# A change to a kernel

A Trainium2 kernel in Tile. Each change is traced through the code before it is run; then its result is given, and at the end why.

## The inputs

From the reference program:

~~~python
D_MODEL = 1024
BATCH = 1
SEQ = 512
DEPTH = 2
N_A_LAYERS = DEPTH // 2
N_B_LAYERS = DEPTH - N_A_LAYERS
EPS = 1e-6
NEG_INF = -1e30
GDN_QK_HEADS = 8
GDN_V_HEADS = 16
GDN_HEAD_DIM = 128
GDN_QK_DIM = GDN_QK_HEADS * GDN_HEAD_DIM
GDN_V_DIM = GDN_V_HEADS * GDN_HEAD_DIM
GDN_CONV_DIM = 2 * GDN_QK_DIM + GDN_V_DIM
GDN_IN_DIM = GDN_CONV_DIM + GDN_V_DIM + 2 * GDN_V_HEADS
GDN_CONV_WIDTH = 4
GDN_CHUNK = 64
SWA_Q_HEADS = 16
SWA_KV_HEADS = 4
SWA_GROUP = SWA_Q_HEADS // SWA_KV_HEADS
SWA_HEAD_DIM = 64
SWA_WINDOW = 128
SWA_BLOCK = 128
REL_BUCKETS = 32
REL_MAX_DISTANCE = 128
D_FF = 2816
FFN_CONV_WIDTH = 3
kernel_name = 'hybrid_gdn_swa_yoco'
_drawn_inputs = setup_inputs
def setup_inputs(seed: int = 0) -> dict:
    key = jax.random.key(seed)
    ks = jax.random.split(key, 24)
    f32 = jnp.float32
    def nrm(k, shape, scale):
        return jax.random.normal(k, shape, f32) * scale
    def gain(k, shape):
        return 1.0 + 0.02 * jax.random.normal(k, shape, f32)
    dt = jnp.exp(jax.random.uniform(ks[5], (N_A_LAYERS, GDN_V_HEADS), f32,
                                    minval=math.log(1e-3), maxval=math.log(1e-1)))
    return {
        'x': nrm(ks[0], (BATCH, SEQ, D_MODEL), 1.0),
        'a_norm_w': gain(ks[1], (N_A_LAYERS, D_MODEL)),
        'a_w_in': nrm(ks[2], (N_A_LAYERS, D_MODEL, GDN_IN_DIM), D_MODEL ** -0.5),
        'a_conv_w': nrm(ks[3], (N_A_LAYERS, GDN_CONV_WIDTH, GDN_CONV_DIM), GDN_CONV_WIDTH ** -0.5),
        'a_a_log': jnp.log(jax.random.uniform(ks[4], (N_A_LAYERS, GDN_V_HEADS), f32,
                                              minval=1.0, maxval=16.0)),
        'a_dt_bias': dt + jnp.log(-jnp.expm1(-dt)),
        'a_out_norm_w': gain(ks[6], (N_A_LAYERS, GDN_HEAD_DIM)),
        'a_w_out': nrm(ks[7], (N_A_LAYERS, GDN_V_DIM, D_MODEL), GDN_V_DIM ** -0.5),
        'kv_norm_w': gain(ks[8], (D_MODEL,)),
        'w_kv': nrm(ks[9], (D_MODEL, 2 * SWA_KV_HEADS * SWA_HEAD_DIM), D_MODEL ** -0.5),
        'b_norm_w': gain(ks[10], (N_B_LAYERS, D_MODEL)),
        'b_w_q': nrm(ks[11], (N_B_LAYERS, D_MODEL, SWA_Q_HEADS * SWA_HEAD_DIM), D_MODEL ** -0.5),
        'b_sinks': nrm(ks[12], (N_B_LAYERS, SWA_Q_HEADS), 0.5),
        'b_w_o': nrm(ks[13], (N_B_LAYERS, SWA_Q_HEADS * SWA_HEAD_DIM, D_MODEL),
                     (SWA_Q_HEADS * SWA_HEAD_DIM) ** -0.5),
        'rel_bias_table': nrm(ks[14], (REL_BUCKETS, SWA_Q_HEADS), 0.5),
        'ffn_norm_w': gain(ks[15], (DEPTH, D_MODEL)),
        'ffn_w_up': nrm(ks[16], (DEPTH, D_MODEL, 2 * D_FF), D_MODEL ** -0.5),
        'ffn_conv_w': nrm(ks[17], (DEPTH, FFN_CONV_WIDTH, 2 * D_FF), FFN_CONV_WIDTH ** -0.5),
        'ffn_conv_b': nrm(ks[18], (DEPTH, 2 * D_FF), 0.02),
        'ffn_w_down': nrm(ks[19], (DEPTH, D_FF, D_MODEL), D_FF ** -0.5),
        'final_norm_w': gain(ks[20], (D_MODEL,)),
    }
def setup_inputs(seed=0):
    import zlib
    import numpy as np
    out = dict(_drawn_inputs(seed))
    spreads = {}
    factors = {'a_out_norm_w': 4.357,
     'kv_norm_w': 8.0,
     'b_norm_w': 8.0,
     'b_sinks': 64.0,
     'ffn_norm_w': 2.879,
     'ffn_conv_b': 3.022,
     'final_norm_w': 8.722}
    for name, (base, spread) in spreads.items():
        noise = np.random.default_rng([zlib.crc32(name.encode()), seed]).standard_normal(out[name].shape)
        drawn = base * np.exp(spread * noise) if base else spread * noise
        out[name] = jnp.asarray(drawn.astype(out[name].dtype))
    for name, factor in factors.items():
        out[name] = (out[name] * factor).astype(out[name].dtype)
    return out
~~~

## The kernel

This version passes the check below. Parts that the changes do not touch are left out, as marked.

~~~python
from contextlib import ExitStack
import concourse.bass as bass
import concourse.tile as tile
from concourse import mybir
from concourse.masks import make_identity
from concourse._compat import with_exitstack
F32 = mybir.dt.float32
F32R = mybir.dt.float32r
BF16 = mybir.dt.bfloat16
AF = mybir.ActivationFunctionType
ALU = mybir.AluOpType
AX = mybir.AxisListType
PSUM = bass.MemoryType.PSUM
DRAM = bass.MemoryType.DRAM
P = 128
T = 512
NC = T // P
D = 1024
KD = D // P
EPS = 1e-6
NEG = -1e30
HQK = 8
HV = 16
DFF = 2816
NF = DFF // P
ORDER = [
# ... lines 27 to 33 left out
SHIFT = {"R": 7, "B": -31, "g": -44, "K": -1, "N": 8, "C": -2, "P": -3, "I": -1, "A": 1, "L": -4, "T": -4}
# ... lines 35 to 61 left out
):
    nc = tc.nc
    V, S, G, PE, SP = nc.vector, nc.scalar, nc.gpsimd, nc.tensor, nc.sync
    cp = ctx.enter_context(tc.tile_pool(name="const", bufs=1))
    cp.tile([P, 40], F32, name="gap_x")
    dp = ctx.enter_context(tc.tile_pool(name="scratch", bufs=1, space=DRAM))
    cnt = [0]
    def nm(s):
        cnt[0] += 1
        return f"{s}_{cnt[0]}"
    wpool = ctx.enter_context(tc.tile_pool(name="weights", bufs=1, side="right"))
    psum = ctx.enter_context(tc.tile_pool(name="ps", bufs=1, space=PSUM))
    BANKS = {"d": 3, "g": 2, "s": 2, "p": 1}
    main = ctx.enter_context(tc.tile_pool(name="main", bufs=1))
    PAIRS = {"sy": 4, "nt": 2, "kT": 2, "qT": 2, "at": 2, "ktok": 2, "vt": 2, "pz": 2, "m32": 1}
    ROWS = {
# ... lines 78 to 93 left out
    def row(tag, dt=F32, n=T):
        return main.tile([P, n], dt, tag=tag, bufs=ROWS[tag], name=nm(tag))
    def pair(tag, dt=F32):
        return main.tile([P, 2, T], dt, tag=tag, bufs=PAIRS[tag], name=nm(tag))
    def bank(tag):
        return psum.tile([P, T], F32, tag=tag, bufs=BANKS[tag], name=nm(tag))
    def const(shape, dt=F32, s="c"):
        return cp.tile(list(shape), dt, name=nm(s))
    def load_stage(w, r0, kt, c0):
        st = wpool.tile([P, 8, 256], F32, tag="stage", bufs=2, name=nm("stage"))
        SP.dma_start(st[:, :kt, :], tiles_of(w, r0, kt, c0))
        return st
    def tiles_of(w, r0, kt, c0):
        return w[r0 : r0 + kt * P, c0 : c0 + 256].rearrange("(k p) c -> p k c", p=P)
    def cast(st, kt, half, m=P):
        hi = wpool.tile([P, 8, P], F32R, tag="whi", bufs=3, name=nm("whi"))
        lo = wpool.tile([P, 8, P], F32R, tag="wlo", bufs=3, name=nm("wlo"))
        src = st[:, :kt, half * P : half * P + m]
        S.copy(hi[:, :kt, :m], src)
        V.tensor_tensor(lo[:, :kt, :m], src, hi[:, :kt, :m].bitcast(F32), op=ALU.subtract)
        return hi, lo
    def load_rows(w, tags):
        rows = [row(t)[:].rearrange("p (k c) -> p k c", k=2) for t in tags]
        for i, r in enumerate(rows):
            SP.dma_start(r, tiles_of(w, 2 * i * P, 2, 0))
        return rows
    def cast_rows(rows, half):
        w = weights()
        for i, r in enumerate(rows):
            cast_to(w, 2 * i, r[:, :, half * P : half * P + P])
        return w
    def weights():
        return [wpool.tile([P, 8, P], F32R, tag=t, bufs=3, name=nm(t)) for t in ("whi", "wlo")]
    def cast_to(w, at, src):
        n = src.shape[1]
        hi, lo = [t[:, at : at + n, :] for t in w]
        S.copy(hi, src)
        V.tensor_tensor(lo, src, hi.bitcast(F32), op=ALU.subtract)
    def mm3(ps, w, kt, xh, xl, first=True, last=True, m=P):
        hi, lo = w
        done = []
        for k in range(kt):
            PE.matmul(ps, hi[:, k, :m], xh[k], start=first and k == 0, stop=False)
            PE.matmul(ps, hi[:, k, :m], xl[k][:], start=False, stop=False)
            done.append(PE.matmul(ps, lo[:, k, :m], xh[k], start=False, stop=last and k == kt - 1))
        return done
    def split(src, hi, lo):
        S.copy(hi[:], src)
        V.tensor_tensor(lo[:], src, hi[:].bitcast(F32), op=ALU.subtract)
    def split_scaled(src, col, hi, lo):
        S.activation(hi[:], src, AF.Identity, scale=col)
        V.scalar_tensor_tensor(lo[:], src, col, hi[:].bitcast(F32), op0=ALU.mult, op1=ALU.subtract)
    def behind(later, earlier):
        info = mybir.DependencyInfo(mybir.DependencyClass.NoSync, mybir.DependencyReason.DATA)
        tc.add_manual_dep(later.ins, earlier.ins.name, info, reason="order of issue")
    def together(makes, *after):
        first = None
        for make in makes:
            if first is None:
                first = make()
                for a in after:
                    behind(first, a)
            else:
                with tc.high_priority(JUMP):
                    behind(make(), first)
    JUMP = 4000000
    def turn_row(ps, src, *after):
        cut = [slice(c * P, (c + 1) * P) for c in range(NC)]
        together([lambda cs=cs: PE.transpose(ps[:, cs], src[:, cs], ident[:]) for cs in cut], *after)
    xs = []
    for c in range(NC):
        xt = main.tile([P, D], F32, tag="sy", bufs=4, name=nm("xt"))
# ... lines 166 to 168 left out
    first = wpool.tile([P, 8, 256], F32, tag="stage", bufs=2, name=nm("stage"))
# ... lines 170 to 183 left out
    S.activation(warm[:], epsc[:], AF.Sqrt)
    def columns(parts, n, s, q=SP, tag="acc", place="g"):
        st = row(tag, n=P)
        r = 0
        for ap in parts:
            k = ap.shape[0]
            q.dma_start(st[r : r + k, :], ap)
            r += k
        ps = bank(place)
        PE.transpose(ps[:, :n], st[:n, :], ident[:n, :n])
        t = const([P, n], s=s)
        V.tensor_copy(t[:], ps[:, :n])
        return t
# ... lines 197 to 208 left out
    NA, NFFN, NKV, NB, CB = 0, 8, 24, 32, 40
    for c in range(NC):
        junk = main.tile([P, D], F32, tag="nt", bufs=2, name=nm("junk"))
# ... lines 212 to 216 left out
    xh, xl = [], []
    for k in range(KD):
        ps = bank("g") if k % 2 else bank("s")
# ... lines 220 to 226 left out
    def conv_silu(ps, t, o):
        acc = row("acc")
        S.activation(acc[:], ps[:], AF.Identity, scale=cw_c[:, 96 + t : 97 + t])
        for d in range(1, 4):
            col = cw_c[:, 32 * (3 - d) + t : 32 * (3 - d) + t + 1]
            V.scalar_tensor_tensor(acc[:, d:], ps[:, : T - d], col, acc[:, d:], op0=ALU.mult, op1=ALU.add)
        S.activation(o, acc[:], AF.Silu)
        return o
    st = [{} for _ in range(4)]
    passes = {}
    def project(c0, i):
        if c0 not in held_stage:
            held_stage[c0] = load_stage(win, 0, 8, c0)
        ps = bank("d")
        passes[c0 + P * i] = mm3(ps[:], cast(held_stage[c0], 8, i), KD, xh, xl)
        return ps
    def key_proj(g, i):
        if i == 0:
            st[g]["k"] = pair("kT")
        conv_silu(project(HQK * P + 256 * g, i), 8 + 2 * g + i, st[g]["k"][:, i, :])
    key_proj(0, 0)
    wpool.tile([P, 120], F32, tag="gap", bufs=1, name="gap_w")
    QKV = 2 * HQK * P + HV * P
    gst = wpool.tile([P, 8, 256], F32, tag="stage", bufs=2, name=nm("gst"))
# ... lines 251 to 263 left out
    R = row("sz")
# ... lines 265 to 283 left out
    gr = row("gr", F32R)[:, :]
# ... lines 285 to 315 left out
    def hc(ap):
        return ap.rearrange("p c h -> p h c")
# ... lines 318 to 330 left out
    Xg = main.tile([P, 4, T], F32, tag="Xg", bufs=1, name="Xg")
# ... lines 332 to 341 left out
    nd = dp.tile([4, 4, NC, 4, 32, 32], F32, name="nd")
    td = dp.tile([4, 4, NC, 4, 32, 32], F32, name="td")
    od = dp.tile([4, P, NC, T], F32, name="od")
    zd = dp.tile([HV, P, T], F32, name="zd")
    yd = dp.tile([HV, P, T], F32, name="yd")
# ... lines 347 to 389 left out
    def key_products(g, i):
        st[g]["nt", i] = pair("nt")
        for j in range(2):
# ... lines 393 to 411 left out
            for b in range(4):
                bs = slice(32 * b, 32 * b + 32)
                SP.dma_start(
                    nd[g, hh, :, b, :, :].rearrange("n s c -> s n c"),
                    nt[bs, :].rearrange("p (n c) -> p n c", n=NC)[:, :, bs],
                )
            st[g]["dt", hh] = dt
    def query_proj(g, i):
        if i == 0:
            st[g]["q"] = pair("qT")
        conv_silu(project(256 * g, i), 2 * g + i, st[g]["q"][:, i, :])
    def query_norms(g):
        for i in range(2):
            ps = bank("g")
            junk = row("va")
            turn_row(ps, st[g]["q"][:, i, :])
            for c in range(NC):
                cs = slice(c * P, (c + 1) * P)
                S.activation(junk[:, cs], ps[:, cs], AF.Square, accum_out=sse[:, 1, 2 * g + i, c : c + 1])
        pr = slice(2 * g, 2 * g + 2)
        V.tensor_scalar(sse[:, 1, pr, :], sse[:, 1, pr, :], EPS, None, op0=ALU.add)
    def query_products(g, i):
        pq = bank("g")
        k, q = st[g]["k"][:, i, :], st[g]["q"][:, i, :]
        cut = [slice(c * P, (c + 1) * P) for c in range(NC)]
        together([lambda cs=cs: PE.matmul(pq[:, cs], k[:, cs], q[:, cs], start=True, stop=True) for cs in cut])
        at = pair("at")
        for j in range(2):
            V.tensor_tensor(at[:, j, :], pq[:], st[g]["dt", 2 * i + j][:], op=ALU.mult)
            st[g]["at", 2 * i + j] = at[:, j, :]
    def key_tokens(g, i):
        ps = bank("g")
        turn_row(ps, st[g]["k"][:, i, :])
        kt = pair("ktok")
        for j in range(2):
            V.tensor_tensor(
                kt[:, j, :].rearrange("p (c t) -> p c t", c=NC),
                ps[:].rearrange("p (c t) -> p c t", c=NC),
                kap[:, 4 * g + 2 * i + j, :].unsqueeze(2).to_broadcast([P, NC, P]),
                op=ALU.mult,
            )
            st[g]["kt", 2 * i + j] = kt[:, j, :]
    def value_proj(g, hh):
        i, j = hh // 2, hh % 2
        v = row("va")
        conv_silu(project(2 * HQK * P + 512 * g + 256 * i, j), 16 + 4 * g + hh, v[:])
        if j == 0:
            st[g]["vt", i] = pair("vt")
        ps = bank("g")
        turn_row(ps, v)
# ... lines 462 to 466 left out
    def solve(g, part):
        if part == 0:
            N = main.tile([64, 32, 32], F32, tag="sy", bufs=4, name=nm("sN"))
            Tm = main.tile([64, 32, 32], F32, tag="sy", bufs=4, name=nm("sT"))
            st[g]["N"], st[g]["T"] = N, Tm
            SP.dma_start(N[:], nd[g].rearrange("h n b s c -> (h n b) s c"))
            tf = Tm[:].rearrange("p a b -> p (a b)")
            G.memset(tf, 0.0)
            G.memset(tf[:, 0:1024:33], 1.0)
        N, Tm = st[g]["N"], st[g]["T"]
        for s in range(8 * part, min(8 * part + 8, 31)):
# ... lines 478 to 484 left out
            )
            V.tensor_tensor(Tm[:, s + 1 : 32, 0:m], Tm[:, s + 1 : 32, 0:m], tv, op=ALU.subtract)
        if part < 3:
            return
        SP.dma_start(td[g].rearrange("h n b s c -> (h n b) s c"), Tm[:])
        for b in range(4):
            bs = slice(32 * b, 32 * b + 32)
            SP.dma_start(
                Xg[bs, :, :].rearrange("p h (n j) -> p (h n) j", n=NC)[:, :, bs],
                td[g, :, :, b, :, :].rearrange("h n c j -> c (h n) j"),
            )
    def levels(g, pr):
        Yt = pair("sy")
        X = Xg[:, 2 * pr : 2 * pr + 2, :]
        V.transpose(Yt[:].rearrange("p h t -> p (h t)"), X.rearrange("p h t -> p (h t)"))
# ... lines 500 to 516 left out
        blocks = lambda ps, r: ps[r : r + 32, 0:256].rearrange("p (n j) -> p n j", n=8)
        V.tensor_scalar(x4[32:64, :, 0:32], blocks(p3, 32), -1.0, None, op0=ALU.mult)
        V.tensor_scalar(y4[0:32, :, 32:64], blocks(p3, 0), -1.0, None, op0=ALU.mult)
        V.tensor_scalar(y4[64:96, :, 96:128], blocks(p3, 64), -1.0, None, op0=ALU.mult)
        half = lambda c: slice(64, 128) if c % 2 == 0 else slice(0, 64)
        other = lambda c: half(c + 1)
        w64 = lambda c: slice(64 * (c // 2), 64 * (c // 2) + 64)
        p6 = bank("p")
        for c in range(8):
            PE.matmul(p6[half(c), w64(c)], n4[0:64, c, 64:128], x4[0:64, c, 0:64], start=True, stop=True)
        p6s = tmp6
        for c in range(2):
            S.copy(p6s[64:128, 256 * c : 256 * c + 256], p6[half(c), 0:256])
        p7 = bank("s")
        for c in range(8):
            k = 256 * (c % 2) + 64 * (c // 2)
            PE.matmul(p7[other(c), w64(c)], p6s[64:128, k : k + 64], y4[64:128, c, 64:128], start=True, stop=True)
        for c in range(2):
            yb = y4[0:64, c : 8 : 2, 64:128]
            V.tensor_tensor(
                yb, yb, p7[other(c), 0:256].rearrange("p (n j) -> p n j", n=4), op=ALU.subtract
            )
        st[g]["y", 2 * pr], st[g]["y", 2 * pr + 1] = Yt[:, 0, :], Yt[:, 1, :]
        G.memset(x4[32:64, :, 0:32], 0.0)
    def scan(g, c):
# ... lines 542 to 544 left out
        hj = [(h, slice(h * P, (h + 1) * P)) for h in range(4)]
        last = []
        if c > 0:
            kS, qS = bank("s"), bank("p")
            terms = []
            for x, t in ((kS, w["k"]), (qS, w["q"])):
                for i in range(2):
                    si = slice(256 * i, 256 * i + 256)
                    terms.append((x[:, si], t[:, i, cs], S0[:, si]))
            together([lambda a=a: PE.matmul(*a, start=True, stop=True) for a in terms], w["last"])
            rr, qe = row("rq"), row("rq")
            for h, js in hj:
# ... lines 557 to 563 left out
                )
                last = [r]
            for h, js in hj:
                S.activation(qe[:, js], qS[:, js], AF.Copy, scale=egc[:, 4 * g + h, c : c + 1])
        pu = bank("s")
        terms = [(pu[:, js], w["y", h][:, cs], rr[:, js] if c > 0 else w["v", h][:, cs]) for h, js in hj]
        together([lambda a=a: PE.matmul(*a, start=True, stop=True) for a in terms], *last)
        us = row("us")
        S.copy(us[:], pu[:])
        terms, pS, po = [], None, bank("s")
        if c < NC - 1:
            pS = bank("p")
            terms += [(pS[:, js], w["kt", h][:, cs], us[:, js]) for h, js in hj]
        terms += [(po[:, js], w["at", h][:, cs], us[:, js]) for h, js in hj]
        together([lambda a=a: PE.matmul(*a, start=True, stop=True) for a in terms])
        if c < NC - 1:
            sn = row("S")
            if c == 0:
                w["last"] = V.tensor_copy(sn[:], pS[:])
            else:
                for h, js in hj:
                    w["last"] = V.scalar_tensor_tensor(
                        sn[:, js],
                        S0[:, js],
# ... lines 588 to 594 left out
        if c > 0:
            V.tensor_tensor(ot[:], qe[:], po[:], op=ALU.add)
        else:
            V.tensor_copy(ot[:], po[:])
        junk = qe if c > 0 else row("rq")
        for h, js in hj:
            S.activation(junk[:, js], ot[:, js], AF.Square, accum_out=sso[:, 4 * g + h, c : c + 1])
        SP.dma_start(od[g, :, c, :], ot[:])
    def out_norms(g):
        hs = slice(4 * g, 4 * g + 4)
        fs = f_c[:, hs, :].rearrange("p (i j) c -> p i j c", i=2)
        V.tensor_scalar(f_c[:, hs, :], sso[:, hs, :], 1.0 / P, None, op0=ALU.mult)
        for j in range(2):
            V.scalar_tensor_tensor(
# ... lines 609 to 617 left out
    def gate_proj(h):
        ps = project(QKV + 256 * (h // 2), h % 2)
        sz = row("sz")
        S.activation(sz[:], ps[:], AF.Silu)
        SP.dma_start(zd[h], sz[:])
    gated = {}
    def gate(h):
        ot = row("ol" if h < 12 else "dt")
        y = row("zl") if h < 12 else row(("va", "va", "us", "p6s")[h - 12])
        o3 = ot[:].rearrange("p (c e) -> p c e", c=NC)
        j = h % 4
        SP.dma_start(o3, od[h // 4, :, :, j * P : (j + 1) * P])
        SP.dma_start(y[:], zd[h])
        for c in range(NC):
            cs = slice(c * P, (c + 1) * P)
# ... lines 633 to 636 left out
        if h < 12:
            SP.dma_start(yd[h], y[:])
        else:
            gated[h] = y
    rb = dp.tile([16, 384], F32, name="rb")
    sink = const([P, 16], s="sink")
    nsink = const([P, 16], s="nsink")
    def bias_rows():
        SP.dma_start(sink[:], b_sinks[0:1, :].to_broadcast([P, 16]))
        V.tensor_scalar(nsink[:], sink[:], -1.0, None, op0=ALU.mult)
        oh_t = row("gr")
        SP.dma_start(oh_t[0:32, 0:P], onehot)
        SP.dma_start(oh_t[0:32, P : P + 16], rel_bias_table)
        rp = bank("g")
        PE.matmul(rp[0:16, 0:P], oh_t[0:32, P : P + 16], oh_t[0:32, 0:P], start=True, stop=True)
        rv = row("zl")
        V.memset(rv[0:16, 0:384], NEG)
        V.tensor_copy(rv[0:16, P - 1 : 2 * P - 1], rp[0:16, 0:P])
        SP.dma_start(rb[:], rv[0:16, 0:384])
    JOBS = {
        "K": key_proj,
# ... lines 658 to 670 left out
    base = tc.cur_priority
    for pos, word in enumerate(" ".join(ORDER).split(), 1):
        name, _, later = word.partition("@")
        a, n = name[0], [int(d) for d in name[1:]]
        target = base + 1000 * (100 + pos + SHIFT.get(a, 0) + int(later or 0))
        with tc.high_priority(tc.cur_priority - target):
            if a in heads:
                (gate_proj if a == "z" else gate)(heads[a])
                heads[a] += 1
            else:
                JOBS[a](*n)
    for t in turned_gates:
        behind(t, passes[0][4])
    ctx.enter_context(tc.high_priority(tc.cur_priority - base - 1000000))
    ROLES = {
        "xh": ["xh"],
        "xl": ["xl"],
        "hsq": ["acc"],
        "sum": ["ol"],
        "pT": ["acc", "acc", "ol"],
        "u": ["sz", "sz", "zl"],
        "ga": ["dt"],
        "va": ["va"],
        "rstd": ["p6s"],
        "qh": ["rq"],
        "ql": ["S"],
        "Ta": ["o"],
        "Tb": ["rq"],
    }
    YROLE = ["kT", "qT", "nt", "nt", "sy", "sy", "kT", "qT", "sy", "sy", "at", "at", "ktok", "ktok", "vt", "vt"]
    turn = {}
    def nxt(role, tags):
        turn[role] = turn.get(role, -1) + 1
        return tags[turn[role] % len(tags)]
    def r2(role, dt=F32):
        return row(nxt(role, ROLES[role]), dt)
    def wide(role):
        return pair(nxt("wide", YROLE), F32R)
    def third_stage():
        return main.tile([P, 6, 256], F32, tag="st3", bufs=1, name=nm("st3"))
    yh, yl = [], []
    for h2 in range(HV // 2):
        a, b = wide("G"), wide("L")
        for j in range(2):
            if h2 < 6:
                yr = row("acc") if h2 == 0 else r2("u")
                SP.dma_start(yr[:], yd[2 * h2 + j])
            else:
                yr = gated[2 * h2 + j]
            split(yr[:], a[:, j, :], b[:, j, :])
            yh.append(a[:, j, :])
            yl.append(b[:, j, :])
    h4 = main.tile([P, 4, T], F32, tag="Xg", bufs=1, name="h4")
    h22 = [pair("pz") for _ in range(2)]
    hT = [h4[:, m, :] for m in range(4)] + [h22[m // 2][:, m % 2, :] for m in range(4)]
    h_pairs = [h4[:, 0:2, :], h4[:, 2:4, :], h22[0][:], h22[1][:]]
    x6 = third_stage()[:].rearrange("p k c -> p (k c)")
    xrows = [row("f")[:] for _ in range(3)] + [x6[:, T * u : T * u + T] for u in range(3)]
    for xr in xrows:
        G.tensor_copy(xr[:, 0:1], f_c[:, 8, 0:1])
    xrows += [row("f")[:] for _ in range(2)]
    for m in range(KD):
        x3 = xrows[m].rearrange("p (c e) -> p c e", c=NC)
        SP.dma_start(x3, x[0, :, m * P : (m + 1) * P].rearrange("(c p) e -> p c e", p=P))
        pt = bank("g")
        turn_row(pt, xrows[m])
        S.copy(hT[m], pt[:])
    for m2 in range(KD // 2):
        sts = [load_stage(a_w_out[0], 1024 * u, 8, 256 * m2) for u in range(2)]
        for j in range(2):
            m = 2 * m2 + j
            ps = bank("d")
            for u in range(2):
                w = cast(sts[u], 8, j)
                mm3(ps[:], w, 8, yh[8 * u : 8 * u + 8], yl[8 * u : 8 * u + 8], first=u == 0, last=u == 1)
            V.tensor_tensor(hT[m], hT[m], ps[:], op=ALU.add)
    def rstd_cols(h):
        acc = None
        for k in range(KD):
            sq = r2("sum" if acc is None else "hsq")
            S.activation(sq[:], h[k], AF.Square)
            if acc is None:
                acc = sq
            else:
                V.tensor_tensor(acc[:], acc[:], sq[:], op=ALU.add)
        ps = bank("g")
        for c in range(NC):
            PE.matmul(ps[:, c : c + 1], acc[:, c * P : (c + 1) * P], onec, start=True, stop=True)
        rt = const([P, NC], s="rt")
        S.activation(rt[:], ps[:, 0:NC], AF.Sqrt, bias=epsc[:, 0:1], scale=1.0 / D)
        V.reciprocal(rt[:], rt[:])
        return rt
    def rstd_rows(h):
        rt = rstd_cols(h)
        dg = third_stage()[:, 0:2, :].rearrange("p k c -> p (k c)")
        V.tensor_tensor(
            dg[:].rearrange("p (c t) -> p c t", c=NC),
            ident[:].unsqueeze(1).to_broadcast([P, NC, P]),
            rt[:].unsqueeze(2).to_broadcast([P, NC, P]),
            op=ALU.mult,
        )
        ps = bank("g")
        PE.matmul(ps[:], ones[:], dg[:], start=True, stop=True)
        r = r2("rstd")
        S.copy(r[:], ps[:])
        return r
    def normed(h, off):
        xh, xl = [], []
        for k in range(KD):
            a, b = r2("xh", F32R), r2("xl", F32R)
            split_scaled(h[k], norm_c[:, off + k : off + k + 1], a, b)
            xh.append(a)
            xl.append(b)
        return xh, xl
    def ffn(l, h, last=False):
        wup, wdn = ffn_w_up[l], ffn_w_down[l]
        uh, ul = normed(h, NFFN + 8 * l)
        rs = rstd_rows(h)
        def tap(j, t):
            i = j * 2 * NF + t
            return fcw[l][:, i : i + 1] if i < 128 else onw_c[:, 4 * l + i - 128 : 4 * l + i - 127]
        def up(w, t, tag):
            ps = bank("d")
            mm3(ps[:], w, KD, uh, ul)
            u = r2("u")
            V.tensor_tensor(u[:], ps[:], rs[:], op=ALU.mult)
            acc = r2(tag)
            b = CB + 2 * NF * l + t
            S.activation(acc[:], u[:], AF.Identity, bias=norm_c[:, b : b + 1], scale=tap(2, t))
            for d in (1, 2):
                V.scalar_tensor_tensor(
                    acc[:, d:], u[:, : T - d], tap(2 - d, t), acc[:, d:], op0=ALU.mult, op1=ALU.add
                )
            return acc
        for t0, t1 in ((0, 12), (12, NF)):
            plain = last and t1 == NF
            rows = form_rows()
            sevens = []
            for t in range(t0, t1, 2):
                if l == 0 and t == 6:
                    bias_rows()
                sg = load_stage(wup, 0, 8, t * P)
                sv = load_stage(wup, 0, 8, DFF + t * P)
                f = []
                for j in range(2):
                    a = up(cast(sg, 8, j), t + j, "ga")
                    S.activation(a[:], a[:], AF.Silu)
                    b = up(cast(sv, 8, j), NF + t + j, "va")
                    V.tensor_tensor(b[:], a[:], b[:], op=ALU.mult)
                    f.append(b)
                sevens.append(forms(*f, rows, plain))
            n = len(sevens)
            parts = (range(0, 3), range(3, n))
            todo = []
            for m2 in range(KD // 2):
                srcs = [tiles_of(wdn, (t0 + 2 * r[0]) * P, 2 * len(r), 256 * m2) for r in parts]
                sts = [down_stage(src) for src in srcs]
                if not (plain and m2 == KD // 2 - 1):
                    todo.append(seven_products(sts, srcs, parts, sevens, h_pairs[m2], m2 % 2))
                    if m2 == 1:
                        for i in (0, 1, 0, 0, 1, 1):
                            next(todo[i])
                    elif m2 > 1:
                        for _ in range(3):
                            next(todo[m2])
                    continue
                xs2 = [x for f in sevens for x in (f["f0"], f["f1"])]
                def last_mm(ps, ws, ts, u):
                    r = parts[u]
                    for i, k in enumerate(range(2 * r[0], 2 * r[-1] + 2)):
                        (hi, lo), (xhi, xlo) = ws[u], xs2[k]
                        PE.matmul(ps, hi[:, i, :], xhi[:, ts], start=k == 0, stop=False)
                        PE.matmul(ps, hi[:, i, :], xlo[:, ts], start=False, stop=False)
                        PE.matmul(ps, lo[:, i, :], xhi[:, ts], start=False, stop=k == 2 * n - 1)
                ws = [cast(sts[u], 2 * len(parts[u]), 0) for u in range(2)]
                ps = bank("d")
                for u in range(2):
                    last_mm(ps[:], ws, slice(0, T), u)
                V.tensor_tensor(h[KD - 2], h[KD - 2], ps[:], op=ALU.add)
                ws = [cast(sts[u], 2 * len(parts[u]), 1) for u in range(2)]
                final(h, lambda ps, ts, u: last_mm(ps, ws, ts, u))
    HALF = [slice(0, 256), slice(256, 512)]
    def form_rows():
        for _ in range(len(YROLE)):
            w = wide("G")
            yield w[:, 0, :]
            yield w[:, 1, :]
        for tag in ("S", "S", "us", "f", "f", "f", "gr"):
            yield row(tag, F32R)[:]
        w = pair("m32", F32R)
        yield w[:, 0, :]
        yield w[:, 1, :]
        yield row("acc", F32R)[:]
    def forms(f0, f1, rows, plain):
        B11, B12, B21, B22 = f0[:, HALF[0]], f0[:, HALF[1]], f1[:, HALF[0]], f1[:, HALF[1]]
        ta, tb = r2("Ta"), r2("Tb")
        V.tensor_tensor(ta[:, HALF[0]], B12, B11, op=ALU.subtract)
        V.tensor_tensor(ta[:, HALF[1]], B22, ta[:, HALF[0]], op=ALU.subtract)
        V.tensor_tensor(tb[:, HALF[0]], B22, B12, op=ALU.subtract)
        V.tensor_tensor(tb[:, HALF[1]], B21, ta[:, HALF[1]], op=ALU.subtract)
        def parts(src, hi, lo):
            S.copy(hi, src)
            V.tensor_tensor(lo, src, hi.bitcast(F32), op=ALU.subtract)
            return hi, lo
        def halves(names, w):
            return {n: [t[:, HALF[i]] for t in w] for i, n in enumerate(names)}
        w1 = parts(f1[:], next(rows), next(rows))
        out = {"f1": w1, **halves(("B21", "B22"), w1)}
        if plain:
            out["f0"] = parts(f0[:], next(rows), next(rows))
            out.update(halves(("B11",), out["f0"]))
        else:
            r = next(rows)
            out["B11"] = parts(B11, r[:, HALF[0]], r[:, HALF[1]])
        out.update(halves(("T1", "T2"), parts(ta[:], next(rows), next(rows))))
        out.update(halves(("T3", "T4"), parts(tb[:], next(rows), next(rows))))
        return out
    turns = [0]
    def down_stage(src):
        kt = src.shape[1]
        turns[0] += 1
        if turns[0] % 3 == 0:
            st = third_stage()
        else:
            st = wpool.tile([P, 8, 256], F32, tag="stage", bufs=2, name=nm("stage"))
        SP.dma_start(st[:, :kt, :], src)
        return st
    END = 100
    def seven_products(sts, srcs, parts, sevens, hp, odd):
        h11, h12, h21, h22 = [hp[:, i, HALF[u]] for i in range(2) for u in range(2)]
        n = len(sevens)
        def blocks(u):
            e, o = slice(0, 2 * len(parts[u]), 2), slice(1, 2 * len(parts[u]), 2)
            return sts[u][:, e, 0:P], sts[u][:, o, 0:P], sts[u][:, e, P : 2 * P], sts[u][:, o, P : 2 * P]
        def product(ps, w, at, form, u, first=True, step=2):
            for i, k in enumerate(parts[u]):
                hi, lo = sevens[k][form]
                wk = at + step * i
                kw = dict(skip_group_check=not first)
                PE.matmul(ps, w[0][:, wk, :], hi, start=first and k == 0, stop=False, **kw)
                PE.matmul(ps, w[0][:, wk, :], lo, start=False, stop=False, **kw)
                PE.matmul(ps, w[1][:, wk, :], hi, start=False, stop=k == n - 1, **kw)
        def add(dst, ps, later=60):
            with tc.high_priority(-later):
                V.tensor_tensor(dst, dst, ps, op=ALU.add)
        a, b, d, c = [bank(t)[:, 0:256] for t in ("d", "g", "s", "d" if odd else "p")]
        for u in range(2):
            A11, A12, A21, A22 = blocks(u)
            nk, end = len(parts[u]), u == 1
            V.tensor_tensor(A21, A21, A22, op=ALU.add)
            w = cast(sts[u], 2 * nk, 0)
            product(a, w, 0, "B11", u)
            if end:
                add(h11, a)
            product(b, w, 1, "B21", u)
            if end:
                add(h11, b)
            V.tensor_tensor(A11, A21, A11, op=ALU.subtract)
            V.tensor_tensor(A12, A12, A11, op=ALU.subtract)
            w = cast(sts[u], 2 * nk, 1)
            product(d, w, 0, "T1", u)
            if end:
                add(h22, d)
            product(c, w, 1, "T4", u)
            if end:
                add(h21, c)
            yield
        e = bank("p" if odd else "g")[:, 0:256]
        w4 = weights()
        for u in range(2):
            w = cast(sts[u], 2 * len(parts[u]), 0)
            product(a, w, 0, "T2", u, first=False)
            product(d, w, 1, "B22", u, first=False)
            A11, A12, A21, A22 = blocks(u)
            V.tensor_tensor(A22, A22, A11, op=ALU.subtract)
            cast_to(w4, 4 * u, A22)
        add(hp.rearrange("p u (v t) -> p (u v) t", v=2)[:, 1:4, :], a.unsqueeze(1).to_broadcast([P, 3, 256]), END)
        add(h12, d, END)
        for u in range(2):
            product(e, w4, 4 * u, "T3", u, step=1)
        add(hp[:, 1, :].rearrange("p (u t) -> p u t", u=2), e.unsqueeze(1).to_broadcast([P, 2, 256]), END)
        yield
    def final(h, last_down):
        hw, acc = [], None
        for k in range(KD):
            t = r2("xh")
            hw.append(t)
            if k == KD - 1:
                break
            V.tensor_scalar(t[:], h[k], onw_c[:, 9 + k : 10 + k], None, op0=ALU.mult)
            sq = r2("sum" if acc is None else "hsq")
            S.activation(sq[:], h[k], AF.Square)
            if acc is None:
                acc = sq
            else:
                V.tensor_tensor(acc[:], acc[:], sq[:], op=ALU.add)
        def turned(hf, c, tag):
            pt = bank(tag)
            for k in range(4):
                PE.transpose(pt[:, k * P : (k + 1) * P], hw[4 * hf + k][:, c * P : (c + 1) * P], ident[:])
            return pt
        CUTS = [(0, 2), (2, 4)]
        parts = [bank("d") for _ in CUTS]
        S.activation(warm[:], acc[:, 0:1], AF.Sqrt)
        front = [turned(0, c, t) for c, t in enumerate(["s", "s", "p", "g"])]
        h7, w7 = h[KD - 1], hw[KD - 1]
        sq7 = r2("hsq")
        rt = const([P, NC], s="rt")
        ts = [slice(a * P, b * P) for a, b in CUTS]
        def finish(u):
            c0, c1 = CUTS[u]
            cs = slice(c0, c1)
            V.tensor_scalar(w7[:, ts[u]], h7[:, ts[u]], onw_c[:, 16:17], None, op0=ALU.mult)
            S.activation(sq7[:, ts[u]], h7[:, ts[u]], AF.Square)
            back = [turned(1, c, "s" if u and c % 2 else "d") for c in range(c0, c1)]
            ps = bank("g")
            for c in range(c0, c1):
                for x in (acc, sq7):
                    PE.matmul(ps[:, c : c + 1], x[:, c * P : (c + 1) * P], onec, start=x is acc, stop=x is sq7)
            S.activation(rt[:, cs], ps[:, cs], AF.Sqrt, bias=epsc[:, 0:1], scale=1.0 / D)
            V.reciprocal(rt[:, cs], rt[:, cs])
            for c in range(c0, c1):
                for hf, pt in enumerate((front[c], back[c - c0])):
                    y = r2("xl")
                    if hf:
                        S.activation(y[:], pt[:], AF.Copy, scale=rt[:, c : c + 1])
                    else:
                        V.tensor_scalar(y[:], pt[:], rt[:, c : c + 1], None, op0=ALU.mult)
                    SP.dma_start(out[0, c * P : (c + 1) * P, hf * T : (hf + 1) * T], y[:])
        n = len(CUTS)
        for u in range(n):
            ps = parts[u][:, 0 : ts[u].stop - ts[u].start]
            last_down(ps, ts[u], 0)
            if u > 0:
                finish(u - 1)
            last_down(ps, ts[u], 1)
            V.tensor_tensor(h7[:, ts[u]], h7[:, ts[u]], ps, op=ALU.add)
        finish(n - 1)
    Vp = main.tile([P, NC, 256], F32, tag="m32", bufs=1, name="Vp")
    def attention(h):
# ... lines 1011 to 1014 left out
        for kv in range(2):
            if kv == 1:
                st = load_stage(w_kv, 0, 8, 256 * kv)
            products = []
            for i in range(2):
                ps = bank("d")
                mm3(ps[:], cast(st, 8, i) if kv else cast_rows(key_weights, i), KD, kxh, kxl)
                products.append(ps)
            if kv == 0:
                rs = rstd_rows(h)
            for i, ps in enumerate(products):
                f = r2("va")
                V.tensor_tensor(f[:], ps[:], rs[:], op=ALU.mult)
                if kv == 0:
                    near, far = keys[i]
                    split(f[:], near[:, 0, :], near[:, 1, :])
                    for a, b in ((slice(0, 64), slice(64, 128)), (slice(64, 128), slice(0, 64))):
                        SP.dma_start(far[a, :, :].bitcast(F32), near[b, :, :].bitcast(F32))
                else:
                    pt = bank("g")
                    for c in range(NC):
                        cs = slice(c * P, (c + 1) * P)
                        turned_values.append(PE.transpose(pt[:, cs], f[:, cs], ident[:]))
                    S.copy(Vp[:, :, i * P : (i + 1) * P], pt[:].rearrange("p (c e) -> p c e", c=NC))
        qxh, qxl = normed(h, NB)
# ... lines 1040 to 1043 left out
        issued = []
        def one_by_one(ps, w, k, xh, xl, first, last):
            hi, lo = w
            issued.append(PE.matmul(ps, hi[:, k, :], xh, start=first, stop=False))
            yield
            PE.matmul(ps, hi[:, k, :], xl, start=False, stop=False)
            yield
            PE.matmul(ps, lo[:, k, :], xh, start=False, stop=last)
            yield
        def query(p):
            if p % 2 == 0:
                stq[p // 2] = load_stage(b_w_q[0], 0, 8, 128 * p)
            bt = r2("u")
            b3 = bt[:].rearrange("p (j k) -> p j k", j=2)
            shifted = bass.AP(toep.tensor, toep.offset + 2 * p * 384, [[1, P], [384, 2], [1, 256]])
            SP.dma_start(b3, shifted)
            ps = bank("d")
            w = cast(stq[p // 2], 8, p % 2)
            for k in range(KD):
                yield from one_by_one(ps[:], w, k, qxh[k], qxl[k][:], k == 0, k == KD - 1)
            qf = r2("va")
            V.scalar_tensor_tensor(qf[:], ps[:], 0.125, rs[:], op0=ALU.mult, op1=ALU.mult)
            qh, ql = r2("qh", F32R), r2("ql", F32R)
            split(qf[:], qh, ql)
            bias[p], queries[p] = b3, (qh, ql)
        half = [slice(64 * j, 64 * j + 64) for j in range(2)]
        def scores(u):
            p, n0 = u // 2, 2 * (u % 2)
# ... lines 1072 to 1074 left out
            sm = cp.tile([P, 12], F32, tag="sm", bufs=4, name=nm("sm"))
            ngm, den, es = sm[:, 0:4], sm[:, 4:8], sm[:, 8:12]
            parts = []
            for n in (n0, n0 + 1):
                e, k0 = r2("ga"), max(n - 1, 0) * P
                W, ns = (n + 1) * P - k0, slice(n * P, (n + 1) * P)
                at = slice(256 * (n % 2), 256 * (n % 2) + W)
                for i, (q, x) in enumerate(((qh, 0), (qh, 1), (ql, 0))):
                    for j, hs in enumerate(half):
                        k = kx[j][hs, x, k0 : k0 + W]
                        PE.matmul(sc[j][:, at], q[hs, ns], k, start=i == 0, stop=i == 2)
                heads[u, n - n0] = (e, k0 // P, W)
            for n in (n0, n0 + 1):
                e, kb0, W = heads[u, n - n0]
                at = slice(256 * (n % 2), 256 * (n % 2) + W)
                for j in range(2):
# ... lines 1091 to 1101 left out
                    )
                    parts.append((ej, i))
            two = lambda t: t.rearrange("p (n j) -> p n j", n=2)
            V.tensor_tensor(
# ... lines 1106 to 1112 left out
            for ej, i in parts:
                V.tensor_scalar(ej, ej, den[:, i : i + 1], None, op0=ALU.mult)
        def turn_back(u):
            for i in range(2):
                e, kb0, W = heads[u, i]
                pt = bank("g")
                for b in range(2 * W // P):
                    PE.transpose(pt[:, b * P : (b + 1) * P], e[:, b * P : (b + 1) * P], ident[:])
                pT = r2("pT")
                S.copy(pT[:, 0 : 2 * W], pt[:, 0 : 2 * W])
                heads[u, i] = (pT, kb0, W)
        def values(u):
# ... lines 1125 to 1129 left out
            for i in range(2):
                pT, kb0, W = heads[u, i]
                nt = W // P
                for kb in range(nt):
                    for j in range(2):
                        PE.matmul(
                            po[half[j], (n0 + i) * P : (n0 + i + 1) * P],
                            Vp[:, kb0 + kb, 64 * g : 64 * g + 64],
                            pT[:, (j * nt + kb) * P : (j * nt + kb + 1) * P],
# ... lines 1139 to 1145 left out
            a, b = at[0][:, p % 2, :], at[1][:, p % 2, :]
            split(po[:], a, b)
            ah.append(a)
            al.append(b)
        def out_tile(m, sts={}):
            if m % 2 == 0:
                sts[m // 2] = load_stage(b_w_o[0], 0, 8, 128 * m)
            return bank("d"), cast(sts[m // 2], 8, m % 2)
        begun = 5
        def early_outputs(opened):
            for m in range(3):
                opened.append(out_tile(m))
                ps, w = opened[m]
                for k in range(begun):
                    yield from one_by_one(ps[:], w, k, ah[k], al[k], k == 0, False)
        def late_outputs(opened, ks):
            for k in ks:
                for ps, w in opened:
                    yield from one_by_one(ps[:], w, k, ah[k], al[k], False, False)
        at, opened = [], []
        def dense():
            for p in range(2, 8):
                yield from query(p)
            yield from early_outputs(opened)
        def take(stream, n):
            for _ in range(n):
                next(stream, None)
        for p in range(2):
            for _ in query(p):
                pass
        for t in turned_values:
            behind(t, issued[3])
        with tc.manual_schedule(engines={mybir.EngineType.PE}):
            stream = dense()
            for u in range(16):
# ... lines 1181 to 1185 left out
                if u > 0:
                    turn_back(u - 1)
                take(stream, 4 if u == 1 else 12 if u < 12 else 11)
            for _ in stream:
                pass
            rest = late_outputs(opened, range(begun, KD - 1))
            take(rest, 9)
            turn_back(15)
# ... lines 1194 to 1196 left out
            for _ in rest:
                pass
            for m, (ps, w) in enumerate(opened):
                for i in range(3):
                    PE.matmul(ps[:], w[i % 2][:, KD - 1, :], (ah, ah, al)[i][-1], start=False, stop=i == 2)
                V.tensor_tensor(hT[m], hT[m], ps[:], op=ALU.add)
        for m in range(3, KD):
            ps, w = out_tile(m)
            mm3(ps[:], w, KD, ah, al)
            V.tensor_tensor(hT[m], hT[m], ps[:], op=ALU.add)
    ffn(0, hT)
    key_weights = load_rows(w_kv, ("f", "f", "f", "gr"))
    attention(hT)
    ffn(1, hT, last=True)
_INS = [
    "x",
# ... lines 1213 to 1217 left out
    "a_out_norm_w",
    "a_w_out",
    "kv_norm_w",
    "w_kv",
# ... lines 1222 to 1233 left out
_OUTS = [((1, T, D), "float32")]
_STARTS = list(range(16)) + [16, 19, 21, 24, 27, 31, 35, 40, 46, 52, 59, 67, 77, 87, 99, 113, 128]
def kernel(**inputs):
# ... lines 1237 to 1247 left out
    for name in _INS + ["onehot"]:
        a = onehot if name == "onehot" else _np.ascontiguousarray(inputs[name])
        arrays[f"in_{name}_dram"] = a
        args.append(nc.dram_tensor(f"in_{name}_dram", a.shape, _mybir.dt.from_np(a.dtype), kind="ExternalInput").ap())
    for i, (shape, dtype) in enumerate(_OUTS):
        dt = _mybir.dt.from_np(_np.dtype(dtype))
        args.append(nc.dram_tensor(f"out_{i}_dram", shape, dt, kind="ExternalOutput").ap())
    with _tile.TileContext(nc) as tc:
# ... lines 1256 to 1259 left out
~~~

## The check

Each version is built for the chip and then run in the instruction-level simulator with its race detector on. The run must end, and the outputs must be finite and agree with the reference within bounds. A version can fail by a data race, a semaphore race, a deadlock, NaN or inf, wrong values, a read of memory that it has not written, or a refusal by the build. The simulator fills memory that was never written with NaN and refuses most reads of bytes that still belong to an earlier tile. Tile gives a tile its slot at its first write; tiles of one tag take their slots in the order in which the code first writes them, while other ready work may be reordered; a deadlock over slots is found when the kernel is built.

## Change 1, to the kernel above

~~~diff
--- before.py
+++ after.py
@@ -735,15 +735,6 @@
         pt = bank("g")
         turn_row(pt, xrows[m])
         S.copy(hT[m], pt[:])
-    for m2 in range(KD // 2):
-        sts = [load_stage(a_w_out[0], 1024 * u, 8, 256 * m2) for u in range(2)]
-        for j in range(2):
-            m = 2 * m2 + j
-            ps = bank("d")
-            for u in range(2):
-                w = cast(sts[u], 8, j)
-                mm3(ps[:], w, 8, yh[8 * u : 8 * u + 8], yl[8 * u : 8 * u + 8], first=u == 0, last=u == 1)
-            V.tensor_tensor(hT[m], hT[m], ps[:], op=ALU.add)
     def rstd_cols(h):
         acc = None
         for k in range(KD):
@@ -950,6 +941,55 @@
             product(e, w4, 4 * u, "T3", u, step=1)
         add(hp[:, 1, :].rearrange("p (u t) -> p u t", u=2), e.unsqueeze(1).to_broadcast([P, 2, 256]), END)
         yield
+    def y_forms():
+        tr = [row(t, F32R)[:] for t in ("dt", "dt", "dt", "dt", "va", "va")]
+        w = pair("m32", F32R)
+        tr += [w[:, 0, :], w[:, 1, :]]
+        tr += [row(t, F32R)[:] for t in ("S", "S", "us", "gr", "f", "f", "f", "acc")]
+        sevens = {}
+        for h2 in (6, 7, 0, 1, 2, 3, 4, 5):
+            if h2 < 6:
+                f0, f1 = [r2("u") for _ in range(2)]
+                for j, yr in enumerate((f0, f1)):
+                    SP.dma_start(yr[:], yd[2 * h2 + j])
+            else:
+                f0, f1 = gated[2 * h2], gated[2 * h2 + 1]
+            B11, B12, B21, B22 = f0[:, HALF[0]], f0[:, HALF[1]], f1[:, HALF[0]], f1[:, HALF[1]]
+            ta, tb = r2("Ta"), r2("Tb")
+            T1, T4, T2, T3 = ta[:, HALF[0]], ta[:, HALF[1]], tb[:, HALF[0]], tb[:, HALF[1]]
+            V.tensor_tensor(T1, B12, B11, op=ALU.subtract)
+            V.tensor_tensor(T2, B22, T1, op=ALU.subtract)
+            V.tensor_tensor(T4, B21, T2, op=ALU.subtract)
+            V.tensor_tensor(T3, B22, B12, op=ALU.subtract)
+            out = {}
+            for t, hi, lo, names in (
+                (ta, r2("xh", F32R)[:], r2("xl", F32R)[:], ("T1", "T4")),
+                (tb, tr[2 * len(sevens)], tr[2 * len(sevens) + 1], ("T2", "T3")),
+            ):
+                split(t[:], hi, lo)
+                for n, half in zip(names, HALF):
+                    out[n] = [hi[:, half], lo[:, half]]
+            g = [yh[2 * h2], yl[2 * h2]], [yh[2 * h2 + 1], yl[2 * h2 + 1]]
+            out["B11"] = [t[:, HALF[0]] for t in g[0]]
+            out["B21"], out["B22"] = [[t[:, half] for t in g[1]] for half in HALF]
+            sevens[h2] = out
+        return [sevens[h2] for h2 in range(HV // 2)]
+    sevens = None
+    for m2 in range(KD // 2):
+        srcs = [tiles_of(a_w_out[0], 1024 * u, 8, 256 * m2) for u in range(2)]
+        sts = [load_stage(a_w_out[0], 1024 * u, 8, 256 * m2) for u in range(2)]
+        if m2 == 0:
+            for j in range(2):
+                m = 2 * m2 + j
+                ps = bank("d")
+                for u in range(2):
+                    w = cast(sts[u], 8, j)
+                    mm3(ps[:], w, 8, yh[8 * u : 8 * u + 8], yl[8 * u : 8 * u + 8], first=u == 0, last=u == 1)
+                V.tensor_tensor(hT[m], hT[m], ps[:], op=ALU.add)
+            sevens = y_forms()
+        else:
+            for _ in seven_products(sts, srcs, (range(0, 4), range(4, 8)), sevens, h_pairs[m2], m2 % 2):
+                pass
     def final(h, last_down):
         hw, acc = [], None
         for k in range(KD):
~~~

### Trace

1. The diff, hunk by hunk.
 - Hunk 1 removes the output projection loop over `m2` (tags stage, whi, wlo, bank "d", `hT`) from its place after the x turns.
 - Hunk 2 adds `y_forms()`. It allocates `tr` from 4 dt, 2 va, one m32 pair, S, S, us, gr, f, f, f, acc. It also uses roles u, Ta, Tb, xh and xl, rereads `yd`, and rereads `gated`.
 - Hunk 2 also puts the loop back. `m2 == 0` keeps the plain products, and `m2` 1..3 go through `seven_products` with parts `range(0, 4), range(4, 8)`.

2. The move itself. Only function definitions, `turns = [0]`, `HALF` and `END` lie between the old and new places. `HALF` and `seven_products` are defined before the new loop runs, and `ffn(0, hT)` is called after it. The instruction order is unchanged for `m2 == 0`.

3. Are the forms those that `seven_products` expects? `forms` makes T1 = B12 - B11, T2 = B22 - T1, T3 = B22 - B12, T4 = B21 - T2.
 - The new code has `T1, T4, T2, T3 = ta[:, HALF[0]], ta[:, HALF[1]], tb[:, HALF[0]], tb[:, HALF[1]]`, then the same four subtractions, with T2 written before T4 reads it.
 - The names are `("T1", "T4")` for ta and `("T2", "T3")` for tb, zipped with `HALF`. That matches where each was written.
 - The layout differs from that in `forms`, but it is consistent within itself.

4. B11, B21 and B22. `g` is a tuple of [yh, yl] for 2*h2 and for 2*h2+1. B11 takes columns 0:256 of the first. B21 and B22 take columns 0:256 and 256:512 of the second, as `halves(("B21", "B22"), w1)` does. Each entry is a two-element list, which suits `hi, lo = sevens[k][form]`.

5. Order of the list. `sevens` is filled in the order 6, 7, 0..5, but the return sorts by h2 from 0 to 7.
 - Product index k = 4u+i reads weight tiles 2i and 2i+1 of `sts[u]`, which are rows (8u+2i)*128 and the next 128. These meet yh[8u+2i] and yh[8u+2i+1], so h2 = 4u+i.
 - First trip k=0, middle k=4 (u=1, i=0, heads 8 and 9), last k=7 (heads 14 and 15): all agree.
 - Start falls at k=0 and stop at k=7 = n-1.

6. Weight indices. The stage holds 8 tiles, and `blocks` slices `0:8:2` and `1:8:2`, four each.
 - Products use wk = 0,2,4,6 or 1,3,5,7 in an 8-tile cast.
 - `cast_to(w4, 4 * u, A22)` writes 0..3, then 4..7. The T3 product reads `4u + i`, 0..7, all written and inside the 8-tile buffer.
 - Four pairs per part fill w4 exactly, where ffn's first half uses three.

7. Does the algebra give the projection? Bank a holds A11·B11 and is added to h11. Later T2 products are accumulated onto it with start=False, and the sum goes to the other three quarters.
 - The Trainium skill's PSUM page says that a matmul without the first flag adds where the bit is set, and that a VectorE access does not change the bits. The products of a cover the same 256 columns throughout, so the sum continues.
 - Banks b, d, c and e are added to h11; h22 then h12; h21; and both halves of row 1. `h_pairs[m2]` is hT[2m2], hT[2m2+1], the same rows as before. x is already in them from `S.copy(hT[m], pt[:])`.

8. PSUM tags. m2=1 takes d,g,s,d, then e in p. m2=2 takes d,g,s,p, then e in g. m2=3 is like m2=1. For m2=2, c needs the p slot that m2=1's e held. Its reader is the END add, which depends only on finished matmuls and on earlier adds to the same rows, and so can run at low priority. For e in g, b has been read by its add in the first phase. No cycle.

9. Weight slots. whi has three. In the second phase the live set is the u=0 cast, w4 and the u=1 cast, at most three. w4 is released after T3, whose inputs are then ready. Two stage slots are both held by one `m2`. The next loads wait only for this generator's reads of the stages, and each generator is drained before the next begins. No circular wait.

10. Do `gated` tiles survive? They lie in va, va, us, p6s (h 12..15).
 - Between their making and `y_forms`, the printed code takes f, st3, Xg, pz, wide pairs and u, and not those tags.
 - h2=6 reads the two va tiles and writes dt rows `tr[0]`, `tr[1]`. h2=7 reads us and p6s and writes `tr[2]`, `tr[3]`.
 - va is first written at h2=0 (`tr[4]`, `tr[5]`), and us at h2=3 (`tr[10]`). Both follow the last read of the gated tiles. The order 6, 7 first closes this.

11. Can u rows block each other? Ten earlier calls leave the turn so that h2=0 takes sz, zl and h2=1 takes sz, sz. T3 needs f0 and f1 together, so h2=1 needs two sz slots. The ROWS lines are left out. The role list sz, sz, zl fits two sz and one zl, but the count cannot be read.

12. The other held rows. They stay live until m2=3.
 - Two va are shown possible by gated 12 and 13. `form_rows` holds S twice, f three times, us, gr, m32 and acc at once, the same set.
 - xh and xl need eight each. `normed` holds eight of each in ffn, so this fits.
 - The f rows of `xrows` are read by turns that precede `y_forms`.
 - dt needs four. `st[g]["dt", hh]` names four per group, yet whether all live together depends on left-out lines. This remains open. Nothing else allocates dt between `y_forms` and the end of m2=3.

13. Reads and dtypes. `yd[2 * h2 + j]` for h2 < 6 covers 0..11, all stored by `gate`. Tile orders the DRAM read after the store. `split` takes APs as well as tiles, since `hi[:]` works on both. All hi/lo outputs are F32R in SBUF, and the matmul output is 256 fp32, within one bank. `out` inside `y_forms` is local, so the kernel's `out` in `final` is untouched.

14. Numbers. The forms come from fp32 y and are split into hi and lo with three products, as ffn does. The few extra additions cost rounding near fp32 size.

15. Weighing. Values, indices, banks and weight slots all close. The riskiest new access is the overwrite of va and us by `tr`, closed by the loop order `(6, 7, 0, 1, 2, 3, 4, 5)`. The residual risk is a slot deadlock if dt has fewer than four slots or sz fewer than two. No printed line shows that, so the forecast is a pass.

Verdict before the run: it passes the check (chance of passing: 82 in 100).

### Result

The version passed the check.

## Why change 1 passed

A near version deadlocked:

~~~text
DeadlockException: Deadlock detected!
Tile va_760_4745 (needed by I-4802, InstTensorCopy from kernel.py::141) is waiting for a slot of tag 'va' of pool 'main' (bufs=2); all of that tag's slots are held by va_676_4325, va_688_4405.
Tile us_765_4750 (needed by I-4850, InstTensorCopy from kernel.py::141) is waiting for a slot of tag 'us' of pool 'main' (bufs=1); all of that tag's slots are held by us_691_4419.
Tile rq_808_4853 (needed by I-4855, InstTensorTensor from kernel.py::961) is waiting for a slot of tag 'rq' of pool 'main' (bufs=2); all of that tag's slots are held by rq_786_4793, rq_804_4841.
[cut]
~~~

From that version to this one:

~~~diff
--- before.py
+++ after.py
@@ -947,6 +947,6 @@
         tr += [w[:, 0, :], w[:, 1, :]]
         tr += [row(t, F32R)[:] for t in ("S", "S", "us", "gr", "f", "f", "f", "acc")]
-        sevens = []
-        for h2 in range(HV // 2):
+        sevens = {}
+        for h2 in (6, 7, 0, 1, 2, 3, 4, 5):
             if h2 < 6:
                 f0, f1 = [r2("u") for _ in range(2)]
@@ -965,5 +965,5 @@
             for t, hi, lo, names in (
                 (ta, r2("xh", F32R)[:], r2("xl", F32R)[:], ("T1", "T4")),
-                (tb, tr[2 * h2], tr[2 * h2 + 1], ("T2", "T3")),
+                (tb, tr[2 * len(sevens)], tr[2 * len(sevens) + 1], ("T2", "T3")),
             ):
                 split(t[:], hi, lo)
@@ -973,6 +973,6 @@
             out["B11"] = [t[:, HALF[0]] for t in g[0]]
             out["B21"], out["B22"] = [[t[:, half] for t in g[1]] for half in HALF]
-            sevens.append(out)
-        return sevens
+            sevens[h2] = out
+        return [sevens[h2] for h2 in range(HV // 2)]
     sevens = None
     for m2 in range(KD // 2):
~~~

The easiest break is a circular wait over slots in `y_forms`. `tr` includes two `va` rows and the `us` row, while `gated` heads 12, 13 and 14 still occupy those tags. With `for h2 in (6, 7, 0, 1, 2, 3, 4, 5)`, the gated tiles are read first, and the splits of their `tb` go to the four `dt` rows (those of `ta` go to `xh` and `xl`) because `tr[2 * len(sevens)]` follows the visit order. The `va` rows are first written at h2=0 and `us` at h2=3, after those reads.

The near version ran `range(HV // 2)` with `tr[2 * h2]`. Counting names from `va_760` and `us_765`, `rq_786` is `tb` of h2=2, `rq_804` that of h2=5 and `rq_808` that of h2=6. The split of h2=2 needed `va_760`, but `va_676_4325` and `va_688_4405` (gated 12 and 13) held both slots until h2=6 read them. The split of h2=5 needed `us_765`, held by `us_691_4419` until h2=7. So both `rq` slots stayed held, and h2=6 could not write `tb`, which left `va` unreleased.

The deciding rule comes from the message and the stated slot rule: a tile waits at its first write for a slot, and the build rejects a cycle.

On a chip. No chip run of this version is shown, and a pass in the simulator leaves that open.

The trace in hindsight. The forecast was right. Step 10 decided it: it named the tiles held in `va`, `us` and `p6s`, and closed the risk with the visiting order. It did not follow the two-slot `rq` link that closes the cycle in the near version. Its list of tags taken in between also omits `row("acc")` for h2=0; that leaves its conclusion intact.

Recounted: the ten earlier `u` calls give sz, zl, then sz, sz; the whi set is at most three; the T3 indices are 0 to 7; `us` is `tr[10]` at h2=3.

Steps 11 and 12 rested on the left-out `ROWS` counts for `sz` and `dt`. The pass settles that these counts cause no slot deadlock, but does not print them.

To carry over. When a block takes long-held tiles of tags whose slots still hold its own later inputs, list for each such tag the last read of the old tile and the first write of the new one in code order. Include the small rotating temporaries, such as `rq` here, that a blocked split keeps occupied.
